# A change to a kernel

A Trainium2 kernel in raw Bass. Each change is traced through the code before it is run; then its result is given, and at the end why.

## The inputs

From the reference program:

~~~python
D_MODEL = 1024
BATCH = 1
SEQ = 512
DEPTH = 2
N_EVEN = (DEPTH + 1) // 2
N_ODD = DEPTH // 2
NORM_EPS = 1e-6
D_FF = 4 * D_MODEL
LRU_WIDTH = D_MODEL // 2
LRU_BLOCKS = 8
LRU_BLOCK = LRU_WIDTH // LRU_BLOCKS
CONV_WIDTH = 4
LRU_C = 8.0
RWKV_WIDTH = D_MODEL // 2
RWKV_HEAD = 64
RWKV_HEADS = RWKV_WIDTH // RWKV_HEAD
DECAY_LORA = 64
AAA_LORA = 64
GATE_LORA = 128
RWKV_LN_EPS = 64e-5
RWKV_COLS = 3 * RWKV_WIDTH + DECAY_LORA + AAA_LORA + GATE_LORA
AB_IN = 2 * LRU_WIDTH + RWKV_COLS
RET_HEADS = 4
RET_QK = D_MODEL
RET_V = 2 * D_MODEL
RET_DK = RET_QK // RET_HEADS
RET_DV = RET_V // RET_HEADS
RET_CHUNK = 128
RET_EPS = 1e-6
ROPE_BASE = 10000.0
RET_IN = 2 * RET_QK + 2 * RET_V
kernel_name = "hybrid_rglru_rwkv7_retention_trunk"
~~~

The reference program's inputs, by name, type and shape:

~~~text
x: float32 [1, 512, 1024]
norm_mix_pre: float32 [2, 1024]
norm_mix_post: float32 [2, 1024]
norm_ffn_pre: float32 [2, 1024]
norm_ffn_post: float32 [2, 1024]
ffn_w_in: float32 [2, 1024, 4096]
ffn_w_out: float32 [2, 4096, 1024]
ab_w_in: float32 [1, 1024, 2816]
ab_w_out: float32 [1, 1024, 1024]
lru_conv_w: float32 [1, 4, 512]
lru_conv_b: float32 [1, 512]
lru_wa: float32 [1, 8, 64, 64]
lru_ba: float32 [1, 512]
lru_wx: float32 [1, 8, 64, 64]
lru_bx: float32 [1, 512]
lru_lambda: float32 [1, 512]
rwkv_mu: float32 [1, 1792]
rwkv_w0: float32 [1, 512]
rwkv_w2: float32 [1, 64, 512]
rwkv_a0: float32 [1, 512]
rwkv_a2: float32 [1, 64, 512]
rwkv_g2: float32 [1, 128, 512]
rwkv_k_k: float32 [1, 512]
rwkv_k_a: float32 [1, 512]
rwkv_r_k: float32 [1, 512]
rwkv_ln_w: float32 [1, 512]
rwkv_ln_b: float32 [1, 512]
ret_w_in: float32 [1, 1024, 6144]
ret_w_out: float32 [1, 2048, 1024]
~~~

## The kernel

This version passes the check below. Parts that the changes do not touch are left out, as marked.

~~~python
from contextlib import ExitStack
import numpy as np
import concourse.bass as bass
from concourse import mybir
F32 = mybir.dt.float32
F32R = mybir.dt.float32r
ALU = mybir.AluOpType
ACT = mybir.ActivationFunctionType
P = 128
D = 1024
T = 512
KT = D // P
TT = T // P
FF = 4 * D
EPS = 1e-6
C = 64
# ... lines 17 to 22 left out
RET_DV = 512
CHUNK = 2048
RING = 3
QUARTERS = 4
def in_chunk(pair):
    return 4 * pair if pair else 1
def out_chunk(pair):
    return 7 + 4 * pair if pair + 1 < PAIRS else 16
AG_CHUNKS = [in_chunk(pair) + 2 for pair in range(PAIRS)]
FFN0_CHUNK = 17
RET_CHUNK0 = FFN0_CHUNK + 8 * QUARTERS
# ... lines 34 to 42 stand in the diff
V_MU_LORA = 2 * 4 * KT
V_LAM = V_MU_LORA + 2
V_MIX = V_LAM + PAIRS
V_ONE = V_MIX + 3 * PAIRS
NVEC = V_ONE + 1
P_W2A2, P_G2, P_WA, P_WX, P_VEC = 0, 128, 256, 320, 384
# ... lines 49 to 56 left out
R_COS, R_SIN, R_DECAY = 0, T, 2 * T
# ... lines 58 to 88 left out
    for at, r, k in ((K_D16T, col, row), (K_D16, row, col)):
# ... lines 90 to 105 left out
class Count:
    def __init__(self):
        self.n = [0] * 8
    def next(self, b):
        self.n[b] += 1
        return self.n[b]
    def now(self, b):
        return self.n[b]
def trunk_kernel(nc, x, weights, pairs, vectors, const, ret_const, last_gain, out):
    with ExitStack() as ctx:
# ... lines 116 to 118 left out
        def S(name):
            name = SERIES_OF.get(name, (name,))[0]
            if name not in sems:
                sems[name] = ctx.enter_context(nc.semaphore(name))
            return sems[name]
        def nth(name, n):
            if name not in SERIES_OF:
                return S(name), n
            _, place, size = SERIES_OF[name]
            return S(name), (n - 1) * size + place + 1
        h = sb("h", [KT, T])
# ... lines 130 to 135 stand in the diff
        sb("ring", RING * 2 * CHUNK + 8)
        raw, WL, WH = [], [], []
        for i in range(RING):
            at = ring + i * 8 * CHUNK
            raw.append(nc.alloc_sbuf_tensor_at(f"raw{i}", [P, CHUNK], F32, offset=at))
            WL.append(nc.alloc_sbuf_tensor_at(f"WL{i}", [P, CHUNK], F32R, offset=at))
            WH.append(nc.alloc_sbuf_tensor_at(f"WH{i}", [P, CHUNK], F32R, offset=at + 4 * CHUNK))
# ... lines 143 to 145 left out
        small = sb("small", [4, TT])
        pre_root, pre_rstd, post_root, post_rstd = (small[:, i, :] for i in range(4))
        epsc = sb("epsc", 3)
        sp = sb("sp", [12, PAIRS])
        squares = sb("squares", [3, TT])
        ARENA = 88512
        start = nc.sbuf_base + (ring - nc.sbuf_base) % 2048
        sb("arena", (start - nc.sbuf_base + ARENA) // 4 + 8)
        class Place:
            def __init__(self, at=start):
                self.at = at
            def __call__(self, name, cols, dt=F32):
                cols = cols if isinstance(cols, list) else [cols]
                t = nc.alloc_sbuf_tensor_at(name, [P] + cols, dt, offset=self.at)
                self.at += (int(np.prod(cols)) * 4 + 31) // 32 * 32
                assert self.at <= start + ARENA, (name, self.at - start)
                return t
        norm = Place()
        sq, sums, hn = norm("sq", [KT, T]), norm("sums", [2, T]), norm("hn", [2, T])
        sum_a, sum_b = sums[:, 0, :], sums[:, 1, :]
        NORM = norm.at
# ... lines 167 to 182 left out
        AH, AL = ffn("AH", [KT, T], F32R), ffn("AL", [KT, T], F32R)
        relu, squared = ffn("relu", [2, T]), ffn("squared", [2, T])
        S_low, gain_row = ffn("S_low", [4, 4, HALF], F32R), ffn("gain_row", D)
        hT = [h[:, :, t * P:(t + 1) * P] for t in range(TT)]
        S_high = nc.alloc_sbuf_tensor_at("S_high", [P, 4, 4, HALF], F32R, offset=start)
        first_squared = nc.alloc_sbuf_tensor_at("first_squared", [P, 4, T], F32, offset=start + 4 * KT * T)
# ... lines 189 to 195 stand in the diff
        qkH, qkL, qk, BH, BL, yv = ([] for _ in range(6))
        for i in range(2):
            at = re.at
            over = Place(at)
            qH, kH = over(f"qH{i}", [2, T], F32R), over(f"kH{i}", [2, T], F32R)
            qL, kL = over(f"qL{i}", [2, T], F32R), over(f"kL{i}", [2, T], F32R)
            over = Place(at + 16 * T)
# ... lines 203 to 207 left out
            yv.append(nc.alloc_sbuf_tensor_at(f"yv{i}", [P, 4, T], F32, offset=re.at))
            BL.append(re(f"BL{i}", [4, T], F32R))
        VH = re("VH", [TT, T], F32R)
        VL = nc.alloc_sbuf_tensor_at("VL", [P, TT, T], F32R, offset=start + 16 * T)
        SC_AT, NSC = [0, 512, 896, 1152], 1280
        SH = re("SH", NSC, F32R)
        Sc = nc.alloc_sbuf_tensor_at("Sc", [P, NSC], F32, offset=re.at)
        SL = re("SL", NSC, F32R)
        rc = re("rc", NRET)
        ysq = hn
        twin = [ctx.enter_context(nc.psum_tensor(f"bank{2 * i}", [P, 2 * T], F32)) for i in range(4)]
        bank = [twin[i // 2][:, i % 2 * T:(i % 2 + 1) * T] for i in range(8)]
# ... lines 220 to 226 left out
        A = [(AH[:, kt, :], AL[:, kt, :]) for kt in range(KT)]
# ... lines 228 to 235 left out
        def pv(q, pair):
            return pp[pair % 2][:, q:q + 1]
        def size(c):
            return CHUNK // 2 if c in AG_CHUNKS else CHUNK
        sums_of_blocks = nc.dram_tensor("sums_of_blocks", (SEVEN, 4, P, CHUNK), F32).ap()
        FACTORS = ((0, False), (1, False), (1, True), (0, True), (3, True), (3, False), (2, True))
# ... lines 242 to 250 stand in the diff
                i = 4 + k
            return weights[FFN1_CHUNK + 8 * q + i]
        def first_half_hi(act, c):
            act.wait_ge(S(f"half_loaded{c}"), 16)
            nc.scalar.activation(WH[c][:, :CHUNK // 2], raw[c][:, :CHUNK // 2], ACT.Copy).then_inc(S("half_hi"), 1)
        def second_half_hi(act, c):
            act.wait_ge(S(f"raw_loaded{c}"), 16)
            nc.scalar.activation(WH[c][:, CHUNK // 2:], raw[c][:, CHUNK // 2:], ACT.Copy).then_inc(S("w_hi"), 1)
        def first_half_lo(dve, c):
            dve.wait_ge(S("half_hi"), c + 1)
            nc.vector.tensor_tensor(WL[c][:, :CHUNK // 2], raw[c][:, :CHUNK // 2], WH[c][:, :CHUNK // 2],
                                    ALU.subtract).then_inc(S("half_lo"), 1)
        def second_half_lo(dve, c):
            dve.wait_ge(S("w_hi"), c + 1)
            nc.vector.tensor_tensor(WL[c][:, CHUNK // 2:], raw[c][:, CHUNK // 2:], WH[c][:, CHUNK // 2:],
                                    ALU.subtract).then_inc(S("w_lo"), 1)
        def split_hi(act, c):
            if c < ALL_CHUNKS:
                i, n = c % RING, size(c)
                act.wait_ge(S(f"raw_loaded{i}"), c // RING * 16 + 16)
                nc.scalar.activation(WH[i][:, :n], raw[i][:, :n], ACT.Copy).then_inc(S("w_hi"), 1)
        def split_lo(dve, c):
            if c < ALL_CHUNKS:
                i, n = c % RING, size(c)
# ... lines 275 to 285 stand in the diff
            dve.wait_ge(S("w_hi"), c + 1)
            nc.vector.tensor_tensor(WL[i][:, m:], raw[i][:, m:], WH[i][:, m:], ALU.subtract).then_inc(S("w_lo"), 1)
        def chunk_ready(pe, c):
            pe.wait_ge(S("w_lo"), c + 1)
        def wtile(c, row, col, width):
            o = row * width + col
            return WH[c % RING][:, o:o + P], WL[c % RING][:, o:o + P]
        def columns(c, j, rows=KT, width=2 * P):
            return [wtile(c, k, j * P, width) for k in range(rows)]
        def units(pe, use, banks, ws, xs, left=0, tile_ready=None, part=None):
            for b in banks if part is None or part[0] == 0 else ():
                n = use.next(b)
                if n > 1:
                    pe.wait_ge(S(f"acc_free{b}"), n - 1)
            for k, (xh, xl) in enumerate(xs):
                if part is not None and not part[0] <= k < part[1]:
                    continue
                if tile_ready:
                    tile_ready(k)
                for b, w in zip(banks, ws):
                    wh, wl = w[k]
                    first = k == (part[0] if part else 0) and b == banks[0]
                    mm = pe.matmul(bank[b][:], wh, xh, start=(k == 0), stop=False)
                    if first and left > 0:
                        mm.then_inc(S("chunk_left"), 1)
                    mm = pe.matmul(bank[b][:], wh, xl, start=False, stop=False)
                    if first and left > 1:
                        mm.then_inc(S("chunk_left"), 1)
                    mm = pe.matmul(bank[b][:], wl, xh, start=False, stop=(k == len(xs) - 1))
                    if k == len(xs) - 1:
                        mm.then_inc(S(f"acc_full{b}"), 1)
# ... lines 317 to 337 left out
        def post_norm_pe(pe, m):
# ... lines 339 to 344 left out
            pe.wait_ge(S("post_rstd"), m + 1)
            spread(pe, 5, post_rstd).then_inc(S("post_spread"), 1)
# ... lines 347 to 351 left out
        def square_f(act, m, kt, use, b):
            act.wait_ge(S(f"acc_free{b}"), use.next(b))
            nc.scalar.activation(sq[:, kt, :], f[:, kt, :], ACT.Square).then_inc(S("fsq"), 1)
        def post_root_act(act, m):
            act.wait_ge(S("post_sums"), m + 1)
            nc.scalar.activation(post_root, bank[4][:, 0:TT], ACT.Sqrt, bias=epsc[:, 0:1],
                                 scale=1.0 / D).then_inc(S("post_root"), 1)
        def h_is_ready(eng, m, kt):
            eng.wait_ge(S("h_odd" if kt % 2 else "h_even"), m * KT // 2 + kt // 2 + 1)
        def first_high(act, kts):
            for kt in kts:
                if kt % 2 == 0:
                    act.wait_ge(S(f"x_loaded{kt // 2}"), 16)
                nc.scalar.activation(XH[:, kt, :], h[:, kt, :], ACT.Copy, scale=gain(0, 0, kt)).then_inc(S("x_hi"), 1)
        def first_squares(act, kts):
            for kt in kts:
                nc.scalar.activation(sq[:, kt, :], h[:, kt, :], ACT.Square).then_inc(S("hsq"), 1)
        def pre_tiles_act(act, m, layer, kind):
            for kt in range(KT):
                h_is_ready(act, m - 1, kt)
                nc.scalar.activation(XH[:, kt, :], h[:, kt, :], ACT.Copy,
                                     scale=gain(layer, kind, kt)).then_inc(S("x_hi"), 1)
                nc.scalar.activation(sq[:, kt, :], h[:, kt, :], ACT.Square).then_inc(S("hsq"), 1)
        def pre_root_act(act, m):
            act.wait_ge(S("pre_sums"), m + 1)
            nc.scalar.activation(pre_root, bank[4][:, 0:TT], ACT.Sqrt, bias=epsc[:, 0:1],
                                 scale=1.0 / D).then_inc(S("pre_root"), 1)
# ... lines 379 to 399 left out
        def pre_rstd_dve(dve, m):
            dve.wait_ge(S("pre_root"), m + 1)
            nc.vector.reciprocal(pre_rstd, pre_root).then_inc(S("pre_rstd"), 1)
# ... lines 403 to 415 left out
        def add_to_h(ops, kt):
            ops.tensor_tensor(h[:, kt, :], h[:, kt, :], hn[:, kt % 2, :],
                              ALU.add).then_inc(S("h_odd" if kt % 2 else "h_even"), 1)
        def residual_dve(dve, m, post, pre=None):
            dve.wait_ge(S("post_root"), m + 1)
            nc.vector.reciprocal(post_rstd, post_root).then_inc(S("post_rstd"), 1)
            dve.wait_ge(S("post_spread"), m + 1)
            for kt in range(KT + 1):
                if kt < KT:
                    if kt >= 2:
                        h_is_ready(dve, m, kt - 2)
                    nc.vector.scalar_tensor_tensor(hn[:, kt % 2, :], f[:, kt, :], gain(*post, kt),
# ... lines 428 to 436 left out
                add_to_h(nc.gpsimd, kt)
        def add_to_f(dve, use, b, m, first):
            n = use.next(b)
            dve.wait_ge(S(f"acc_full{b}"), n)
            if first:
# ... lines 442 to 448 stand in the diff
                                  h[:, kt, t * P:(t + 1) * P], eye)
            mm.then_inc(S("h_turned"), 1)
        def turn_h_act(act, t):
            act.wait_ge(S("h_turned"), t + 1)
# ... lines 453 to 537 stand in the diff
                return [(S_high[:, i, k, early], S_low[:, i, k, early]) for k in range(4)]
            return ([(AH[:, k, early], AL[:, k, early]) for k in range(4)],
                    [(AH[:, 4 + k, early], AL[:, 4 + k, early]) for k in range(4)],
                    [(AH[:, 4 + k, late], AL[:, 4 + k, late]) for k in range(4)],
                    summed(0), summed(1), summed(3), summed(2))
        SEVEN_BANKS = ((4, 5), (6, 7), (0, 1), (2, 3), (4, 5), (2, 3), (4, 5))
        ADDED = (False, False, False, False, True, True, True)
        def seven_pe(pe, use, c, q, done):
            for i, banks in enumerate(SEVEN_BANKS):
                ci = c + 4 + i
                chunk_ready(pe, ci)
                for t, b in enumerate(banks):
                    u = use.next(b)
                    if u > 1:
                        pe.wait_ge(S(f"acc_free{b}"), u - 1)
                    for k, (xh, xl) in enumerate(blocks_of(q, t)[i]):
                        if t == 0 and i < 2:
                            pe.wait_ge(S("a_lo"), done + 4 * i + k + 1)
                        if t == 0 and i == 3:
                            pe.wait_ge(S("sums_lo"), 4 * q + k + 1)
                        wh, wl = (w[ci % RING][:, k * T:(k + 1) * T] for w in (WH, WL))
                        mm = pe.matmul(bank[b][:], xh, wh, start=(k == 0 and not ADDED[i]), stop=False, skip_group_check=True)
                        if t == 0 and k == 0:
                            mm.then_inc(S("chunk_left"), 1)
                        pe.matmul(bank[b][:], xh, wl, start=False, stop=False, skip_group_check=True)
                        mm = pe.matmul(bank[b][:], xl, wh, start=False, stop=(k == 3), skip_group_check=True)
                    mm.then_inc(S(f"acc_full{b}"), 1)
# ... lines 565 to 574 stand in the diff
        def sums_low(dve, q, k):
            dve.wait_ge(S("sums_hi"), 4 * q + k + 1)
            nc.vector.tensor_tensor(S_low[:, :, k, :], S_both[:], S_high[:, :, k, :], ALU.subtract).then_inc(S("sums_lo"), 1)
        ADDENDS = (((0, 0, 1),), ((0, 0, 1),), ((1, 0, -1),), ((1, 1, 1),), ((0, 1, 1),), ((0, 1, 1),), ((1, 0, 1), (1, 1, 1)))
        added = {}
        def seven_dve(dve, use, c, q):
            for i, banks in enumerate(SEVEN_BANKS):
                for t, b in enumerate(banks):
                    u = use.next(b)
                    dve.wait_ge(S(f"acc_full{b}"), u)
                    for tokens, outputs, sign in ADDENDS[i]:
                        to = fT[:, 2 * tokens + t, outputs * T:(outputs + 1) * T]
                        last = added.get((tokens, outputs, t))
                        added[tokens, outputs, t] = b, u
                        if last:
                            dve.wait_ge(S(f"acc_free{last[0]}"), last[1])
                        if not last:
# ... lines 592 to 601 stand in the diff
            if n:
                dve.wait_ge(S("sums_lo"), n)
            a11, a21 = first_squared[:, k, 0:HALF], first_squared[:, k, HALF:T]
            a12, a22 = squared[:, k % 2, 0:HALF], squared[:, k % 2, HALF:T]
            nc.vector.tensor_tensor(S_both[:, 0, :], a21, a22, ALU.add).then_inc(S("s_step"), 1)
            nc.vector.tensor_tensor(S_both[:, 2, :], a11, a21, ALU.subtract).then_inc(S("s_step"), 1)
            dve.wait_ge(S("s_step"), 4 * n + 1)
            nc.vector.tensor_tensor(S_both[:, 1, :], S_both[:, 0, :], a11, ALU.subtract).then_inc(S("s_step"), 1)
            dve.wait_ge(S("s_step"), 4 * n + 3)
            nc.vector.tensor_tensor(S_both[:, 3, :], a12, S_both[:, 1, :], ALU.subtract).then_inc(S("s_step"), 1)
        def weight_sums(pool):
            pieces = [(q, slice(j * T, (j + 1) * T)) for q in range(SEVEN) for j in range(PIECES)]
            def load(n):
                q, cols = pieces[n]
                if n >= 2:
                    pool.wait_ge(S("sums_stored"), 16 * (n - 1))
                at = FFN1_CHUNK + 8 * q + 4
# ... lines 619 to 625 stand in the diff
                               ).then_inc(S("sums_stored"), 16)
            pool.wait_ge(S("sums_stored"), 16 * len(pieces))
        def weight_sums_dve(dve, n):
            dve.wait_ge(S(f"block_loaded{n % 2}"), n // 2 * 16 + 16)
            b11, b21, b12, b22 = (block[n % 2][:, i, :] for i in range(4))
            nc.vector.tensor_tensor(b11, b12, b11, ALU.subtract).then_inc(S("sum_step"), 1)
            dve.wait_ge(S("sum_step"), 4 * n + 1)
            nc.vector.tensor_tensor(b12, b22, b12, ALU.subtract).then_inc(S("sum_step"), 1)
            dve.wait_ge(S("sum_step"), 4 * n + 2)
            nc.vector.tensor_tensor(b22, b22, b11, ALU.subtract).then_inc(S("sum_step"), 1)
            dve.wait_ge(S("sum_step"), 4 * n + 3)
            nc.vector.tensor_tensor(b21, b22, b21, ALU.subtract).then_inc(S("sum_step"), 1)
        def quarter_at(c0, layer, q):
            return FFN1_AT[q] if layer else c0 + 8 * q
        def ffn_pe(pe, use, c0, m, layer):
            for q in range(QUARTERS):
                done = 8 * QUARTERS * layer + 8 * q
                c = quarter_at(c0, layer, q)
                def a_tile(kt):
                    pe.wait_ge(S("a_lo"), done + kt + 1)
                for j in range(0, 8 if layer else 16, 2):
                    cj = c + j // 2
                    if q == 0 and j == 0:
                        chunk_ready(pe, cj + 1)
                        ws = [columns(cj + k // 2, k % 2) for k in range(4)]
# ... lines 651 to 656 left out
                        continue
                    if q == 0 and j == 2:
                        continue
                    chunk_ready(pe, cj)
                    for k in range(2):
                        left = 0 if k else 2 if q == 0 and j == 4 else 1
                        units(pe, use, [(j + k) % 4], [columns(cj, k)], X if j < 8 else A, left,
                              a_tile if j == 8 and k == 0 else None)
                        if layer and q == 1 and j < 4:
                            t = j + k
                            if t >= 2:
                                pe.wait_ge(S("h_by_token"), 2 * t - 2)
                            else:
                                for b in (4 + 2 * t, 5 + 2 * t):
                                    pe.wait_ge(S(f"acc_free{b}"), use.now(b))
                            turn_h_pe(pe, t)
# ... lines 673 to 682 stand in the diff
            for q in range(QUARTERS):
# ... lines 684 to 694 stand in the diff
                    else:
                        use.next(b)
                    if j % 2 == 0 and (q or j):
# ... lines 698 to 707 stand in the diff
            dve.wait_ge(S("rb_ready"), m + 1)
            for q in range(QUARTERS):
                done = 8 * QUARTERS * layer + 8 * q
                c = quarter_at(c0, layer, q)
                for j in range(8 if layer else 16):
                    b = j % 4
                    if j < 8:
                        u = use.next(b)
                        dve.wait_ge(S(f"acc_full{b}"), u)
                        if j >= 2:
                            dve.wait_ge(S("a_lo"), done + j - 1)
                        nc.vector.scalar_tensor_tensor(relu[:, j % 2, :], bank[b][:], 0.0, rB[:], ALU.max,
# ... lines 720 to 738 stand in the diff
                        if q == QUARTERS - 1 and j in (12, 14):
# ... lines 740 to 751 stand in the diff
            if pair == 0 and name in ("k", "r"):
                return 2 if name == "k" else 7
            return 1 if name in ("r", "v") else 0
        def in_unit(pe, use, name, pair, part=(0, KT)):
            k, half = UNITS[name]
            c = in_chunk(pair) + k
            new = name in ("k", "ax", "ag")
            if new and part[0] == 0 and c != 1:
                chunk_ready(pe, c)
            units(pe, use, [in_bank(name, pair)], [columns(c, half, KT, P if name == "ag" else 2 * P)], X,
                  1 if new and part[0] == 0 and (name != "k" or pair == 0) else 0, part=part)
        def in_evac(dve, use, name, pair):
            b = in_bank(name, pair)
            n = use.next(b)
            dve.wait_ge(S(f"acc_full{b}"), n)
# ... lines 767 to 770 left out
            nc.vector.tensor_tensor(dst, bank[b][:], rB[:], ALU.mult).then_inc(S(f"acc_free{b}"), 1)
            dve.wait_ge(S(f"acc_free{b}"), n)
        CH = [(i, par, j) for i in range(NCH // 2) for par in range(2) for j in range(2)]
        def square(half, i):
            at = half * (T // 2) + i * C
            return slice(at, at + C)
        def vectors_to_t(pe, pr, lhsT, rhs, signal, left=0):
            for n, (i, par, j) in enumerate(CH):
                rows, cols = ROWS[j], slice((2 * i + par) * C, (2 * i + par + 1) * C)
                mm = pe.matmul(bank[2 * pr + j][ROWS[par], i * C:(i + 1) * C], lhsT[rows, cols], rhs[rows, cols],
                               start=True, stop=True)
                if left and n == 0:
                    mm.then_inc(S("chunk_left"), 1)
# ... lines 784 to 844 left out
        LAST = PAIRS - 1
# ... lines 846 to 851 left out
        def out_units(pe, use, pair, ms=range(KT)):
# ... lines 853 to 932 left out
        def chunks_pe(pe, use, p):
# ... lines 934 to 945 left out
            pe.wait_ge(S("acc_free1"), use.now(1))
# ... lines 947 to 1018 left out
            for c in range(1, NCH):
# ... lines 1020 to 1031 left out
                if c == 6 and p in FILLED:
                    mm.then_inc(S("chunk_left"), 1)
# ... lines 1034 to 1039 left out
        def front_act(act, use, p):
# ... lines 1041 to 1049 left out
            if p:
                was("y_heads")
                nc.scalar.activation(by_parity(ARK), blocks_of_twin(3), ACT.Square).then_inc(S("yc_sq"), 1)
# ... lines 1053 to 1057 left out
            if p:
                was("y_var")
                nc.scalar.activation(lnroot[:], bank[6][:, 0:8], ACT.Sqrt, bias=epsc[:, 1:2],
                                     scale=1.0 / C).then_inc(S("ln_root"), 1)
            if p < PAIRS:
                if p == 0:
                    need("k_mixed")
                    nc.scalar.activation(W[7][:], W[1][:], ACT.Square, scale=pv(Q_KK, p)).then_inc(S("kk_sq"), 1)
                need("cumlog")
                nc.scalar.activation(W[9][:], W[5][:], ACT.Exp, scale=EXP_HALF).then_inc(S("dec_inv"), 1)
                nc.scalar.activation(W[8][:], W[5][:], ACT.Exp, scale=-EXP_HALF).then_inc(S("dec"), 1)
                need("cumlog_before")
                nc.scalar.activation(W[10][:], W[6][:], ACT.Exp, scale=-EXP_HALF).then_inc(S("dec_before"), 1)
                if p:
                    need("k_mixed")
                    nc.scalar.activation(W[7][:], W[1][:], ACT.Square, scale=pv(Q_KK, p)).then_inc(S("kk_sq"), 1)
                need("kk_floor")
                nc.scalar.activation(kkroot[:], kkm[:], ACT.Sqrt).then_inc(S("kk_root"), 1)
# ... lines 1076 to 1080 left out
            if p < PAIRS:
# ... lines 1082 to 1088 left out
                nc.scalar.activation(Kt[:], ARB[:], ACT.Tanh, scale=sp[:, 10, p:p + 1]).then_inc(S("lru_tanh"), 1)
                need("lru_tanh")
                nc.scalar.activation(ARB[:], ARB[:], ACT.Exp, scale=sp[:, 11, p:p + 1]).then_inc(S("lru_a"), 1)
                nc.scalar.activation(Kt[:], Kt[:], ACT.Sqrt).then_inc(S("lru_root"), 1)
# ... lines 1093 to 1145 left out
        def front_dve(dve, use, p):
# ... lines 1147 to 1172 left out
            def head_inverse():
                was("ln_root")
                nc.vector.reciprocal(lninv[:], lnroot[:]).then_inc(S("ln_inv"), 1)
# ... lines 1176 to 1178 left out
            if p == PAIRS:
                last = [out_bank(m, LAST - 1) for m in range(KT)]
# ... lines 1181 to 1212 left out
            nc.vector.reciprocal(kkinv[:], kkroot[:]).then_inc(S("kk_inv"), 1)
# ... lines 1214 to 1379 left out
        def ret_pe(pe, use, m):
            for hd in range(RET_HEADS):
# ... lines 1382 to 1395 left out
                else:
# ... lines 1397 to 1403 left out
                    for b in (2, 3, 4, 5):
                        pe.wait_ge(S(f"acc_free{b}"), use.now(b))
                for half in range(2):
                    cv = c + 2 + half
                    chunk_ready(pe, cv)
                    for k in range(4):
                        kt = half * 4 + k
                        wh, wl = (w[cv % RING][:, k * T:(k + 1) * T] for w in (WH, WL))
                        for t in range(TT):
                            tok = slice(t * P, (t + 1) * P)
                            mm = pe.matmul(bank[2 + t][:], XH[:, kt, tok], wh, start=(kt == 0), stop=False)
                            if k == 0 and t == 0:
                                mm.then_inc(S("chunk_left"), 1)
                            mm = pe.matmul(bank[2 + t][:], XH[:, kt, tok], wl, start=False, stop=False)
                            if k == 0 and t == 0 and half == 0 and hd == 0:
                                mm.then_inc(S("chunk_left"), 1)
# ... lines 1420 to 1431 left out
                for J in range(TT):
                    tok, n = slice(J * P, (J + 1) * P), T - J * P
# ... lines 1434 to 1439 left out
                for E in range(4):
                    dv = slice(E * P, (E + 1) * P)
                    for J in range(TT):
                        to, at = bank[2 + E][:, J * P:], slice(SC_AT[J], SC_AT[J] + T - J * P)
# ... lines 1444 to 1457 left out
                spread(pe, 7, post_rstd).then_inc(S("y_spread"), 1)
# ... lines 1459 to 1462 left out
                banks = ret_out_banks(hd)
# ... lines 1464 to 1486 left out
        def ret_act(act, use, m):
            for hd in range(RET_HEADS):
# ... lines 1489 to 1504 left out
                for t in range(TT):
                    nc.scalar.activation(VH[:, t, :], bank[2 + t][:], ACT.Copy,
                                         scale=pre_rstd[:, t:t + 1]).then_inc(S("v_hi"), 1)
                def gate(E):
                    act.wait_ge(S(f"acc_free{E % 2}"), use.next(E % 2))
                    nc.scalar.activation(sg[:, E, :], sg[:, E, :], ACT.Silu).then_inc(S("silu"), 1)
                gate(0)
                for J in range(TT):
                    at = slice(SC_AT[J], SC_AT[J] + T - J * P)
                    act.wait_ge(S("decayed"), n4 + J + 1)
                    nc.scalar.activation(SH[:, at], Sc[:, at], ACT.Copy).then_inc(S("s_hi"), 1)
                split_hi(act, c + 6)
                gate(1)
                for E in range(4):
# ... lines 1519 to 1521 left out
                    nc.scalar.activation(ysq[:, E % 2, :], bank[2 + E][:], ACT.Square).then_inc(S("ysq_ready"), 1)
                gate(2)
                act.wait_ge(S("ysq_used"), hd + 1)
                nc.scalar.activation(post_root, bank[6][:, 0:TT], ACT.Sqrt, bias=epsc[:, 0:1],
                                     scale=1.0 / RET_DV).then_inc(S("y_root"), 1)
# ... lines 1527 to 1544 left out
        def ret_dve(dve, use, m):
# ... lines 1546 to 1551 left out
            for hd in range(RET_HEADS):
# ... lines 1553 to 1562 left out
                for i, dst in enumerate(qk[here]):
                    b = 6 * i
                    n0, n1 = use.next(b), use.next(b + 1)
                    dve.wait_ge(S(f"acc_full{b}"), n0)
                    dve.wait_ge(S(f"acc_full{b + 1}"), n1)
# ... lines 1568 to 1572 left out
                    nc.vector.tensor_tensor(rt[:, 2, :], two[:], cos, ALU.mult).then_inc(S(f"acc_free{b + 1}"), 1)
                    nc.vector.tensor_tensor(rt[:, 3, :], one[:], sin, ALU.mult).then_inc(S(f"acc_free{b}"), 1)
                    dve.wait_ge(S(f"acc_free{b + 1}"), n1)
                    dve.wait_ge(S(f"acc_free{b}"), n0)
# ... lines 1577 to 1588 left out
                def gate_out(E):
                    n = use.next(E % 2)
                    dve.wait_ge(S(f"acc_full{E % 2}"), n)
                    nc.vector.tensor_tensor(sg[:, E, :], bank[E % 2][:], rB[:],
                                            ALU.mult).then_inc(S(f"acc_free{E % 2}"), 1)
                gate_out(0)
                for J in range(TT):
                    dve.wait_ge(S("scores"), n4 + J + 1)
                    at = R_DECAY + T * hd
                    nc.vector.tensor_tensor(Sc[:, SC_AT[J]:SC_AT[J] + T - J * P], bank[2 + J][:, 0:T - J * P],
                                            rc[:, at:at + T - J * P], ALU.mult).then_inc(S("decayed"), 1)
                for J in range(TT):
                    at = slice(SC_AT[J], SC_AT[J] + T - J * P)
                    dve.wait_ge(S("s_hi"), n4 + J + 1)
                    nc.vector.tensor_tensor(SL[:, at], Sc[:, at], SH[:, at], ALU.subtract).then_inc(S("s_lo"), 1)
# ... lines 1604 to 1615 left out
                nc.vector.reciprocal(post_rstd, post_root).then_inc(S("y_inv"), 1)
# ... lines 1617 to 1632 left out
                banks = ret_out_banks(hd)
# ... lines 1634 to 1647 left out
        def _(sync):
# ... lines 1649 to 1660 left out
            for c in range(2, ALL_CHUNKS):
                if c >= RING:
                    sync.wait_ge(S("chunk_left"), c - RING + 2)
                if c == FFN1_CHUNK:
                    sync.wait_ge(S("sums_stored"), 16 * SEVEN * PIECES)
                sync.dma_start(raw[c % RING][:, :size(c)], chunk_source(c)).then_inc(S(f"raw_loaded{c % RING}"), 16)
            for t in range(TT):
                for n in range(2):
                    sync.wait_ge(S("out_ready"), 2 * t + n + 1)
                    to = out[t * P:(t + 1) * P, n * T:(n + 1) * T].rearrange("p (k c) -> p k c", c=P)
                    sync.dma_start(to, hT[t][:, 4 * n:4 * n + 4, :]).then_inc(S("out_stored"), 16)
            sync.wait_ge(S("out_stored"), 2 * TT * 16)
        @program.gpsimd
        def _(pool):
            nc.gpsimd.memset(rB[:], 0.0).then_inc(S("zeros_ready"), 1)
            nc.gpsimd.memset(epsc[:, 0:1], EPS).then_inc(S("eps"), 1)
            nc.gpsimd.memset(epsc[:, 1:2], LN_EPS).then_inc(S("eps"), 1)
# ... lines 1678 to 1686 left out
            for m in range(3):
# ... lines 1688 to 1693 left out
                if m == 2:
                    pool.wait_ge(S("sums_lo"), 4 * SEVEN)
                    pool.dma_start(gain_row[:], last_gain).then_inc(S("gain_loaded"), 16)
# ... lines 1697 to 1725 left out
        def _(act):
# ... lines 1727 to 1730 left out
            nc.scalar.activation(sp[:, 2, :], sp[:, 1, :], ACT.Exp, scale=-1.0).then_inc(S("sp_exp"), 1)
# ... lines 1732 to 1744 left out
            nc.scalar.activation(epsc[:, 2:3], epsc[:, 0:1], ACT.Sigmoid).then_inc(S("sigmoid_table"), 1)
# ... lines 1746 to 1763 left out
        def _(dve):
# ... lines 1765 to 1772 left out
            def step(ins):
                ins.then_inc(S("sp_step"), 1)
# ... lines 1775 to 1816 left out
            for j, (U, dst) in enumerate(((Ur, lora), (Uk, gate_in))):
                n = use.next(j)
                dve.wait_ge(S(f"acc_full{j}"), n)
                V.tensor_tensor(U[:, 1:], bank[j][:], rB[:], ALU.mult).then_inc(S(f"acc_free{j}"), 1)
                dve.wait_ge(S(f"acc_free{j}"), n)
# ... lines 1822 to 1842 left out
def tile_rows(w, rows, cols):
    part = w[rows, cols]
# ... lines 1845 to 1884 left out
        for half in range(2):
            chunks.append(tile_rows(r_in, s(half * D // 2, D // 2), s(2 * D + hd * T, T)))
        for half in range(2):
            chunks.append(tile_rows(r_in, every, s(4 * D + hd * T + half * 2 * P, 2 * P)))
        for half in range(2 if hd else 0):
# ... lines 1890 to 1933 left out
~~~

## The check

Each version is built for the chip and then run in the instruction-level simulator with its race detector on. The run must end, and the outputs must be finite and agree with the reference within bounds. A version can fail by a data race, a semaphore race, a deadlock, NaN or inf, wrong values, a read of memory that it has not written, or a refusal by the build. The simulator fills memory that was never written with NaN and refuses most reads of bytes that still belong to an earlier tile.

## Change 1, to the kernel above

~~~diff
--- before.py
+++ after.py
@@ -34,9 +34,9 @@
 RET_AT = [RET_CHUNK0 + c for c in (0, 6, 14, 22)]
 RET_LAST = RET_HEADS - 1
 FFN1_CHUNK = RET_CHUNK0 + 8 * RET_HEADS
-SEVEN = 3
+SEVEN = QUARTERS
 FFN1_AT = [FFN1_CHUNK + 11 * q for q in range(SEVEN + 1)]
-ALL_CHUNKS = FFN1_AT[SEVEN] + 8
+ALL_CHUNKS = FFN1_AT[SEVEN]
 HALF = T // 2
 PIECES = CHUNK // T
 V_NORM = 0
@@ -130,6 +130,7 @@
         f_at = (nc.sbuf_base + 31) // 32 * 32
         f = sb("f", [KT, T])
         fT = nc.alloc_sbuf_tensor_at("fT", [P, TT, D], F32, offset=f_at)
+        x_at = (nc.sbuf_base + 31) // 32 * 32
         XH = sb("XH", [KT, T], F32R)
         XL = sb("XL", [KT, T], F32R)
         ring = (nc.sbuf_base + 31) // 32 * 32
@@ -189,7 +190,7 @@
         S_both = nc.alloc_sbuf_tensor_at("S_both", [P, 4, HALF], F32, offset=ffn.at - 4 * D)
         blocks_at = ffn.at - 4 * D - 16 * 2 * T
         block = [nc.alloc_sbuf_tensor_at(f"block{i}", [P, 4, T], F32, offset=blocks_at + i * 16 * T) for i in range(2)]
-        uT = nc.alloc_sbuf_tensor_at("uT", [P, TT, D], F32, offset=start)
+        uT = nc.alloc_sbuf_tensor_at("uT", [P, TT, D], F32, offset=x_at)
         gates = Place()
         sg, rt = gates("sg", [4, T]), gates("rt", [4, T])
         re = Place(NORM)
@@ -242,9 +243,8 @@
         def chunk_source(c):
             if c < FFN1_CHUNK:
                 return weights[c][:, :size(c)]
-            q = min((c - FFN1_CHUNK) // 11, SEVEN)
-            i = c - FFN1_AT[q]
-            if q < SEVEN and i >= 4:
+            q, i = (c - FFN1_CHUNK) // 11, (c - FFN1_CHUNK) % 11
+            if i >= 4:
                 k, is_sum = FACTORS[i - 4]
                 if is_sum:
                     return sums_of_blocks[q, k]
@@ -275,11 +275,15 @@
                 dve.wait_ge(S("w_hi"), c + 1)
                 nc.vector.tensor_tensor(WL[i][:, :n], raw[i][:, :n], WH[i][:, :n], ALU.subtract).then_inc(S("w_lo"), 1)
         def split_halves_hi(act, c, n):
+            if c >= ALL_CHUNKS:
+                return
             i, m = c % RING, CHUNK // 2
             act.wait_ge(S(f"raw_loaded{i}"), c // RING * 16 + 16)
             nc.scalar.activation(WH[i][:, :m], raw[i][:, :m], ACT.Copy).then_inc(S("first_hi"), 1)
             nc.scalar.activation(WH[i][:, m:], raw[i][:, m:], ACT.Copy).then_inc(S("w_hi"), 1)
         def split_halves_lo(dve, c, n):
+            if c >= ALL_CHUNKS:
+                return
             i, m = c % RING, CHUNK // 2
             dve.wait_ge(S("first_hi"), n + 1)
             nc.vector.tensor_tensor(WL[i][:, :m], raw[i][:, :m], WH[i][:, :m], ALU.subtract)
@@ -442,7 +446,6 @@
                 nc.vector.tensor_copy(f[:, m, :], bank[b][:]).then_inc(S(f"acc_free{b}"), 1)
             else:
                 nc.vector.tensor_tensor(f[:, m, :], f[:, m, :], bank[b][:], ALU.add).then_inc(S(f"acc_free{b}"), 1)
-        TOKEN_BANKS = ((4, 5, 6, 7), (0, 1, 2, 3))
         def turn_h_pe(pe, t):
             for kt in range(KT):
                 mm = pe.transpose(bank[4 + 2 * (t % 2) + kt // 4][:, kt % 4 * P:(kt % 4 + 1) * P],
@@ -453,85 +456,6 @@
             for n in range(2):
                 to = hT[t][:, 4 * n:4 * n + 4, :]
                 nc.scalar.activation(to, bank[4 + 2 * (t % 2) + n].rearrange("p (k c) -> p k c", c=P), ACT.Copy).then_inc(S("h_by_token"), 1)
-        def out_by_token_pe(pe, use, c, done):
-            for n, banks in enumerate(TOKEN_BANKS):
-                for b in banks:
-                    u = use.next(b)
-                    if u > 1:
-                        pe.wait_ge(S(f"acc_free{b}"), u - 1)
-                for half in range(2):
-                    cj = c + 4 + 2 * n + half
-                    chunk_ready(pe, cj)
-                    for t, b in enumerate(banks):
-                        tok = slice(t * P, (t + 1) * P)
-                        for k in range(4):
-                            kt = 4 * half + k
-                            if n == 0 and t == 0:
-                                pe.wait_ge(S("a_lo"), done + kt + 1)
-                            wh, wl = (w[cj % RING][:, k * T:(k + 1) * T] for w in (WH, WL))
-                            mm = pe.matmul(bank[b][:], AH[:, kt, tok], wh, start=(kt == 0), stop=False)
-                            if t == 0 and k == 0:
-                                mm.then_inc(S("chunk_left"), 1)
-                            pe.matmul(bank[b][:], AH[:, kt, tok], wl, start=False, stop=False)
-                            mm = pe.matmul(bank[b][:], AL[:, kt, tok], wh, start=False, stop=(kt == KT - 1))
-                        if half == 1:
-                            mm.then_inc(S(f"acc_full{b}"), 1)
-        def out_by_token_act(act, use, c, q):
-            for n, banks in enumerate(TOKEN_BANKS):
-                split_hi(act, c + 6 + 2 * n)
-                for t, b in enumerate(banks):
-                    u = use.next(b)
-                    if q == QUARTERS - 1:
-                        act.wait_ge(S(f"acc_free{b}"), u)
-                        if n * TT + t >= 2:
-                            act.wait_ge(S("token_squares"), n * TT + t - 1)
-                        nc.scalar.activation(hn[:, t % 2, :], fT[:, t, n * T:(n + 1) * T], ACT.Square,
-                                             accum_out=squares[:, n, t:t + 1]).then_inc(S("token_squares"), 1)
-                        if n:
-                            act.wait_ge(S("token_sum"), t + 1)
-                            nc.scalar.activation(post_root[:, t:t + 1], squares[:, 2, t:t + 1], ACT.Sqrt,
-                                                 bias=epsc[:, 0:1], scale=1.0 / D).then_inc(S("token_root"), 1)
-                    if t == 1:
-                        split_hi(act, c + 7 + 2 * n)
-        def out_by_token_dve(dve, use, c, q):
-            def part(x, t, n):
-                return x[:, t, n * T:(n + 1) * T]
-            def stored(t):
-                dve.wait_ge(S("token_rstd"), t + 1)
-                for n in range(2):
-                    dve.wait_ge(S("token_term"), n * TT + t + 1)
-                    u, at = part(uT, t, n).rearrange("p (k c) -> p k c", c=P), hT[t][:, 4 * n:4 * n + 4, :]
-                    nc.vector.scalar_tensor_tensor(at, u, post_rstd[:, t:t + 1], at, ALU.mult, ALU.add).then_inc(S("out_ready"), 1)
-            for n, banks in enumerate(TOKEN_BANKS):
-                split_lo(dve, c + 6 + 2 * n)
-                for t, b in enumerate(banks):
-                    u = use.next(b)
-                    dve.wait_ge(S(f"acc_full{b}"), u)
-                    if q == 0:
-                        nc.vector.tensor_copy(part(fT, t, n), bank[b][:]).then_inc(S(f"acc_free{b}"), 1)
-                    else:
-                        nc.vector.tensor_tensor(part(fT, t, n), part(fT, t, n), bank[b][:],
-                                                ALU.add).then_inc(S(f"acc_free{b}"), 1)
-                    if q == QUARTERS - 1:
-                        dve.wait_ge(S("gain_loaded"), 16)
-                        dve.wait_ge(S(f"acc_free{b}"), u)
-                        nc.vector.tensor_tensor(part(uT, t, n), part(fT, t, n), gain_row[:, n * T:(n + 1) * T],
-                                                ALU.mult).then_inc(S("token_term"), 1)
-                        if n:
-                            dve.wait_ge(S("token_squares"), TT + t + 1)
-                            nc.vector.tensor_tensor(squares[:, 2, t:t + 1], squares[:, 0, t:t + 1], squares[:, 1, t:t + 1],
-                                                    ALU.add).then_inc(S("token_sum"), 1)
-                            if t == 0:
-                                dve.wait_ge(S("h_by_token"), 2 * TT)
-                            else:
-                                stored(t - 1)
-                            dve.wait_ge(S("token_root"), t + 1)
-                            nc.vector.reciprocal(post_rstd[:, t:t + 1],
-                                                 post_root[:, t:t + 1]).then_inc(S("token_rstd"), 1)
-                    if t == 1:
-                        split_lo(dve, c + 7 + 2 * n)
-            if q == QUARTERS - 1:
-                stored(TT - 1)
         def blocks_of(q, t):
             early, late = slice(t * P, (t + 1) * P), slice(HALF + t * P, HALF + (t + 1) * P)
             def summed(i):
@@ -565,10 +489,54 @@
         def seven_act(act, use, c, q):
             for i, banks in enumerate(SEVEN_BANKS):
                 split_halves_hi(act, c + 6 + i, 7 * q + i)
-                for b in banks:
-                    use.next(b)
+                now = [use.next(b) for b in banks]
                 if i == 0:
                     sums_high(act, q, 3)
+                if q < QUARTERS - 1:
+                    continue
+                for t, b in enumerate(banks):
+                    if i in (1, 5):
+                        act.wait_ge(S(f"acc_free{b}"), now[t])
+                        out_square(act, t, i // 5)
+                    if i == 6:
+                        act.wait_ge(S("first_final"), t + 1)
+                        out_square(act, 2 + t, 0)
+                        act.wait_ge(S(f"acc_free{b}"), now[t])
+                        out_square(act, 2 + t, 1)
+                        out_root(act, 2 + t)
+                if i == 5:
+                    out_root(act, 0)
+                    out_root(act, 1)
+        OUT_ORDER = [(0, 0), (1, 0), (0, 1), (1, 1), (2, 0), (2, 1), (3, 0), (3, 1)]
+        def out_part(x, t, n):
+            return x[:, t, n * T:(n + 1) * T]
+        def out_square(act, t, n):
+            k = OUT_ORDER.index((t, n))
+            if k >= 2:
+                act.wait_ge(S("token_squares"), k - 1)
+            nc.scalar.activation(hn[:, k % 2, :], out_part(fT, t, n), ACT.Square,
+                                 accum_out=squares[:, n, t:t + 1]).then_inc(S("token_squares"), 1)
+        def out_root(act, t):
+            act.wait_ge(S("token_sum"), t + 1)
+            nc.scalar.activation(post_root[:, t:t + 1], squares[:, 2, t:t + 1], ACT.Sqrt, bias=epsc[:, 0:1],
+                                 scale=1.0 / D).then_inc(S("token_root"), 1)
+        def out_term(dve, t, n):
+            dve.wait_ge(S("gain_loaded"), 16)
+            nc.vector.tensor_tensor(out_part(uT, t, n), out_part(fT, t, n), gain_row[:, n * T:(n + 1) * T],
+                                    ALU.mult).then_inc(S("token_term"), 1)
+        def out_sum(dve, t):
+            dve.wait_ge(S("token_squares"), OUT_ORDER.index((t, 1)) + 1)
+            nc.vector.tensor_tensor(squares[:, 2, t:t + 1], squares[:, 0, t:t + 1], squares[:, 1, t:t + 1],
+                                    ALU.add).then_inc(S("token_sum"), 1)
+        def out_stored(dve, t):
+            dve.wait_ge(S("token_root"), t + 1)
+            nc.vector.reciprocal(post_rstd[:, t:t + 1], post_root[:, t:t + 1]).then_inc(S("token_rstd"), 1)
+            dve.wait_ge(S("token_rstd"), t + 1)
+            dve.wait_ge(S("h_by_token"), 2 * TT)
+            for n in range(2):
+                dve.wait_ge(S("token_term"), OUT_ORDER.index((t, n)) + 1)
+                u, at = out_part(uT, t, n).rearrange("p (k c) -> p k c", c=P), hT[t][:, 4 * n:4 * n + 4, :]
+                nc.vector.scalar_tensor_tensor(at, u, post_rstd[:, t:t + 1], at, ALU.mult, ALU.add).then_inc(S("out_ready"), 1)
         def sums_high(act, q, k):
             act.wait_ge(S("s_step"), 16 * q + 4 * k + 4)
             nc.scalar.activation(S_high[:, :, k, :], S_both[:], ACT.Copy).then_inc(S("sums_hi"), 1)
@@ -592,10 +560,27 @@
                             ins = nc.vector.tensor_scalar(to, bank[b][:], float(sign), None, ALU.mult)
                         else:
                             ins = nc.vector.tensor_tensor(to, to, bank[b][:], ALU.add if sign > 0 else ALU.subtract)
+                        if q == QUARTERS - 1 and i == 6 and outputs == 0:
+                            ins.then_inc(S("first_final"), 1)
                     ins.then_inc(S(f"acc_free{b}"), 1)
+                    if q == QUARTERS - 1 and i in (1, 5):
+                        dve.wait_ge(S(f"acc_free{b}"), u)
+                        out_term(dve, t, i // 5)
+                    if q == QUARTERS - 1 and i == 6:
+                        dve.wait_ge(S("first_final"), t + 1)
+                        out_term(dve, 2 + t, 0)
+                        dve.wait_ge(S(f"acc_free{b}"), u)
+                        out_term(dve, 2 + t, 1)
+                        out_sum(dve, 2 + t)
                 split_halves_lo(dve, c + 6 + i, 7 * q + i)
                 if i == 1:
                     sums_low(dve, q, 3)
+                if q == QUARTERS - 1 and i >= 5:
+                    for t in range(2):
+                        if i == 5:
+                            out_sum(dve, t)
+                    for t in range(2):
+                        out_stored(dve, 2 * (i - 5) + t)
         def activation_sums(dve, q, k):
             n = 4 * q + k
             dve.wait_ge(S("a_square"), 8 * QUARTERS + 8 * q + 4 + k + 1)
@@ -619,7 +604,7 @@
                 pool.dma_start(block[n % 2][:], weights[at:at + 4, :, cols].rearrange("k p c -> p k c")
                                ).then_inc(S(f"block_loaded{n % 2}"), 16)
             for n, (q, cols) in enumerate(pieces):
-                pool.wait_ge(S("a_lo"), 8 * (n // 4) + 4 + n % 4)
+                pool.wait_ge(S("a_lo"), min(8 * (n // 4) + 4 + n % 4, 24))
                 load(n)
                 pool.wait_ge(S("sum_step"), 4 * n + 4)
                 pool.dma_start(sums_of_blocks[q, :, :, cols].rearrange("k p c -> p k c"), block[n % 2][:]
@@ -673,10 +658,7 @@
                 if layer:
                     if q == 1:
                         pe.wait_ge(S("h_by_token"), 2 * TT)
-                    if q < SEVEN:
-                        seven_pe(pe, use, c, q, done)
-                    else:
-                        out_by_token_pe(pe, use, c, done)
+                    seven_pe(pe, use, c, q, done)
             if not layer:
                 post_norm_pe(pe, m)
         def ffn_act(act, use, c0, m, layer):
@@ -684,11 +666,11 @@
                 c = quarter_at(c0, layer, q)
                 for j in range(8 if layer else 16):
                     b = j % 4
-                    if layer and q < SEVEN and j > 4:
+                    if layer and j > 4:
                         sums_high(act, q, j - 5)
                     if j < 8:
                         act.wait_ge(S(f"acc_free{b}"), use.next(b))
-                        n = HALF if layer and q < SEVEN and j < 4 else T
+                        n = HALF if layer and j < 4 else T
                         nc.scalar.activation(AH[:, j, :n], relu[:, j % 2, :n], ACT.Square).then_inc(S("a_hi"), 1)
                     elif q == QUARTERS - 1:
                         square_f(act, m, j - 8, use, b)
@@ -698,10 +680,8 @@
                         split_hi(act, c + j // 2 + 2)
                     if layer and q == 1 and j < 4:
                         turn_h_act(act, j)
-                if layer and q < SEVEN:
+                if layer:
                     seven_act(act, use, c, q)
-                elif layer:
-                    out_by_token_act(act, use, c, q)
             if not layer:
                 post_root_act(act, m)
         def ffn_dve(dve, use, c0, m, layer):
@@ -720,19 +700,19 @@
                                                        ALU.mult).then_inc(S(f"acc_free{b}"), 1)
                         dve.wait_ge(S(f"acc_free{b}"), u)
                         n, square = T, squared[:, j % 2, :]
-                        if layer and q < SEVEN and j < 4:
+                        if layer and j < 4:
                             n, square = HALF, first_squared[:, j, :]
                         if layer and q + j // 6:
-                            dve.wait_ge(S("s_step"), 16 * min(q, SEVEN) + (4 * (j - 5) if j >= 6 and q < SEVEN else 0))
+                            dve.wait_ge(S("s_step"), 16 * q + (4 * (j - 5) if j >= 6 else 0))
                         nc.vector.tensor_tensor(square, relu[:, j % 2, :], relu[:, j % 2, :], ALU.mult).then_inc(S("a_square"), 1)
                         dve.wait_ge(S("a_square"), done + j + 1)
                         dve.wait_ge(S("a_hi"), done + j + 1)
                         nc.vector.tensor_tensor(AL[:, j, :n], square[:, :n], AH[:, j, :n], ALU.subtract).then_inc(S("a_lo"), 1)
                         if layer and j == 6:
                             split_lo(dve, c + 5)
-                        if layer and q < SEVEN and j > 4:
+                        if layer and j > 4:
                             sums_low(dve, q, j - 5)
-                        if layer and q < SEVEN and j >= 4:
+                        if layer and j >= 4:
                             activation_sums(dve, q, j - 4)
                     else:
                         add_to_f(dve, use, b, j - 8, q == 0)
@@ -740,12 +720,10 @@
                             post_sum_dve(dve, m, j // 2 - 6)
                     if j % 2 == 0 and (q or j) and not (layer and j == 6):
                         split_lo(dve, c + j // 2 + 2)
-                    if not layer and q < SEVEN and j in (9, 11, 13, 15):
-                        weight_sums_dve(dve, 4 * q + j // 2 - 4)
-                if layer and q < SEVEN:
+                    if not layer and j in ((1, 3, 5, 7) if q == QUARTERS - 1 else (9, 11, 13, 15)):
+                        weight_sums_dve(dve, 4 * q + j // 2 % 4)
+                if layer:
                     seven_dve(dve, use, c, q)
-                elif layer:
-                    out_by_token_dve(dve, use, c, q)
         UNITS = {"k": (0, 1), "r": (0, 0), "v": (1, 0), "ax": (1, 1), "ag": (2, 0)}
         ROWS = (slice(0, C), slice(C, P))
         def in_bank(name, pair):
~~~

### Trace

1. Hunks in order.
 - Constants: SEVEN 3→4; ALL_CHUNKS becomes FFN1_CHUNK+44, from +41.
 - `x_at` is added before XH, and `uT` moves from `start` to `x_at`.
 - `chunk_source` applies the 11-chunk map to every quarter.
 - `split_halves_hi/lo` return at c >= ALL_CHUNKS.
 - TOKEN_BANKS and the three `out_by_token_*` functions go.
 - `seven_act` and `seven_dve` gain the final normalisation: semaphores first_final, token_squares, token_sum, token_root, token_rstd, token_term, gain_loaded; buffers fT, uT, hn, squares, gain_row.
 - `weight_sums` caps its a_lo wait at 24.
 - `ffn_pe/act/dve` take the seven-product path in all quarters.
 - `weight_sums_dve` runs at j = 1, 3, 5, 7 in quarter 3.

2. Placement of `uT`. It is TT*D*4 = 4*1024*4 = 16384 bytes per partition, and XH is KT*T*4 = 16384 bytes. `sb("XH", ...)` follows `x_at`, so uT covers XH, give or take the alignment. Could PE still read X? The last X reads are the quarter 3, j < 8 units. DVE waits `acc_full{b}` for each of these before it reaches `seven_dve`, so the reads are over. The old place, `start`, now holds live S_high in quarter 3, and uT no longer touches it.

3. Chunk source for quarter 3. FFN1_AT[3] = FFN1_CHUNK+33, so c−FFN1_CHUNK = 33..43 gives q = 3, i = 0..10. The removed token code used chunk 4+2n+half for output half n and row half `half`. `weight_sums_dve` names blocks 0..3 as b11, b21, b12, b22, which is the same order. The weights of quarter 3 already have the needed layout. `sums_of_blocks` has SEVEN = 4 entries.

4. Splits in quarter 3: c = +33, and i = 0..6 asks for +39..+45. The guard drops +44 and +45, on both engines alike. first_hi counts n = 7*3+i stay contiguous up to i = 4, so no waited index is skipped.

5. Weight sums: there are 16 pieces. For n = 12 the pool waits a_lo >= min(28, 24) = 24, which is reached after quarter 2. `load(12)` needs sums_stored 176, from stores 0..10. DVE at q = 3, j = 1 computes 4*3 + 0 = 12 and waits block_loaded0 >= 112, the seventh load of that slot. j = 3, 5, 7 give 13, 14, 15. For q < 3, j = 9 gives 4 % 4 = 0 and j = 15 gives 7 % 4 = 3. The pool waits sum_step 4n+4 before each store, and nothing here waits on later DVE work. Sync waits 16*4*4 = 256 = 16 stores. This closes.

6. What shares the arena tail? `gain_row` is the last ffn allocation, D floats = 4096 bytes, and `S_both` sits at `ffn.at - 4 * D` with 4*256*4 = 4096 bytes. They are the same bytes, hence the pool's guard in `m == 2`: `pool.wait_ge(S("sums_lo"), 4 * SEVEN)`, then `pool.dma_start(gain_row[:], last_gain).then_inc(S("gain_loaded"), 16)`. With SEVEN = 4 the threshold is 16; it was 12.

7. When does sums_lo reach 16? `sums_low` increments it once per call. In `ffn_dve`, j = 5, 6, 7 call k = 0, 1, 2; in `seven_dve`, `if i == 1: sums_low(dve, q, 3)`. Quarters 0..2 give 12. In quarter 3, j = 5, 6, 7 bring 13, 14, 15. The sixteenth is issued on DVE in `seven_dve` at i = 1, after the loop over `banks` and after `split_halves_lo`.

8. What precedes that on the DVE stream in quarter 3? At i = 0, banks 4 and 5 are added to fT and no out_term is called. At i = 1, t = 0, b = 6: the add increments acc_free6, then `if q == QUARTERS - 1 and i in (1, 5):` is true, and `out_term(dve, t, i // 5)` begins with `dve.wait_ge(S("gain_loaded"), 16)`. sums_lo is then 15.

9. Can gain_loaded reach 16 otherwise? The printed increment is the pool DMA behind the wait for sums_lo >= 16. The sixteenth sums_lo increment lies behind the very DVE wait that needs gain_loaded. DVE waits for the pool and the pool waits for DVE. `activation_sums` confirms one increment per call, since it waits `sums_lo` >= n with n = 4*q + k. In the old version the threshold 12 was met at quarter 2, i = 1, long before the gain wait in the last quarter, so the cycle is new. Some pool lines around this loop are left out; the printed wait and DMA suffice.

10. Would other engines break the cycle? Act's `sums_high(act, q, 3)` runs at i = 0 and only raises sums_hi. PE reaches i = 3 and waits `S("sums_lo")` >= 4*3 + 3 + 1 = 16 at k = 3, so it blocks too. Act at i = 1 may square fT for t = 0, and then stops at acc_free7 for t = 1, since DVE never evacuates bank 7. Sync stops at chunk_left and out_ready.

11. Remaining places. The new readers of fT follow acc_free or first_final waits. hn slots are reused with a token_squares wait of k−1. `OUT_ORDER` matches Act's sequence (0,0), (1,0), (0,1), (1,1), then the pairs for t = 2 and 3. The DVE term order is the same. `out_stored` waits token_root and token_rstd before post_rstd is used. The operands are fp32 SBUF tensors with [P,1] scalars, on Act and DVE. No earlier fault appears.

12. Weighing: layer 0, retention and quarters 0..2 of the last layer have all their signals. The circular wait of steps 7–9 is met on every schedule: gain_loaded is needed at i = 1 before the sums_lo that permits it. The forecast is a deadlock in the last quarter of the second feed-forward.

Verdict before the run: it deadlocks (chance of passing: 3 in 100).

### Result

The version deadlocked.

~~~text
DeadlockException: Deadlock detected!
simulate(): machine quiescent with 14 timeline(s) still parked — deadlock:
  Core 0: DVE waits for PL, PL waits for DVE.
  Core 0: DVE is stuck at I-13051 (TensorTensor, kernel.py:525): gain_loaded (Sem138) is 0 and must be >= 16. PL I-625 (DMACopy, kernel.py:1674) would add 16, but PL is stuck at it.
  Core 0: PL is stuck at I-625 (DMACopy, kernel.py:1674): sums_lo (Sem137) is 15 and must be >= 16. DVE I-13063 (TensorTensor, kernel.py:545) would add 1, but comes 7 instr
~~~

## Trying a fix

Steps 7 to 9 found this: DVE's I-13051 is `out_term` lacking `gain_loaded` (0 of 16), PL's I-625 is the `gain_row` DMA lacking `sums_lo` (15 of 16), and the cut line names I-13063 in `sums_low`. The sixteenth `sums_low` must precede `out_term`.

~~~diff
--- before.py
+++ after.py
@@ -574,5 +574,5 @@
                         out_sum(dve, 2 + t)
                 split_halves_lo(dve, c + 6 + i, 7 * q + i)
-                if i == 1:
+                if i == 0:
                     sums_low(dve, q, 3)
                 if q == QUARTERS - 1 and i >= 5:
~~~

`sums_low` now needs only Act's `sums_high(act, q, 3)`, issued at i == 0 behind the split that DVE already awaits. At count 16 both readers of `S_both` are done, so the gain DMA may overwrite it. PE reads the fourth `S_low` slice only from i == 3, behind `sums_lo`. The final normalisation runs for the first time and could hide a race, but its counts and orders agree. Chance of passing: 88 in 100.

The patched version passed the check.

The pass confirms that the cycle is gone and that the final normalisation agrees with the reference in the simulator; the patched version was not run on a chip. It cures the fault and keeps the change. `sums_low(dve, q, 3)` moves in all four quarters, so DVE now waits for Act's fourth `sums_high` before it evacuates banks 6 and 7 at i = 1. Moving it in quarter 3 alone would have sufficed.

## Why change 1 failed

The deciding rule comes from the code: a wait must not precede, on its own engine, the increment that its signaller needs. Before the change the guard on the bytes shared by `gain_row` and `S_both` asked for three quarters of `sums_low`, all issued before the quarter that used `gain_row`.

A chip would hang too (not run): the Trainium skill's page on debugging hangs lists unsatisfiable semaphore waits as a cause.

The trace in hindsight. The forecast before the first run was right, by the right cause. Steps 7 to 9 decided it.

Step 10 is false in "PE reaches i = 3 and waits `S("sums_lo")`": i = 3 first needs `chunk_ready` for c + 7 = +40, whose low half `split_halves_lo` makes after the blocked loop of i = 1. PE stops there. Its "Sync stops at chunk_left and out_ready" is false in its second half: the load of chunk +42 waits on `chunk_left` for PE's first matmul of +40, so sync stays in the chunk loop and never reaches `out_ready`.

Step 5 is false in "reached after quarter 2": `a_lo` is 24 at j = 7 of quarter 2.

Step 9 left the unseen pool lines open; the message settles them by naming the DMA, and the pass of the patched version bears the cause out.

To carry over. When a change raises the count that guards a DMA over shared bytes, or moves the first wait for that DMA, find the increment that meets the count and check that it does not stand behind that wait, either on the same engine or through a wait of another engine.
